# A change to a kernel

A Trainium2 kernel in Tile. Each change is traced through the code before it is run; then its result is given, and at the end why.

## The inputs

From the reference program:

~~~python
D_MODEL = 2048
BATCH = 1
SEQ = 256
DEPTH = 2
N_EVEN = (DEPTH + 1) // 2
N_ODD = DEPTH // 2
NORM_EPS = 1e-6
NEG_INF = -1e30
ROPE_THETA = 10000.0
D_FF = 4 * D_MODEL
NSA_HEADS = 8
NSA_KV_HEADS = 2
NSA_GROUP = NSA_HEADS // NSA_KV_HEADS
NSA_DH = 128
CMP_LEN = 32
CMP_STRIDE = 16
SLC_LEN = 64
SLC_TOPN = 16
WIN = 512
Q_BLOCK = 128
SLC_FORCE = 1e4
NSA_W = NSA_HEADS * NSA_DH
NSA_KV_W = NSA_KV_HEADS * NSA_DH
NSA_COLS = NSA_W + 6 * NSA_KV_W + 3 * NSA_HEADS
RW_HEADS = 16
RW_DH = 64
RW_W = RW_HEADS * RW_DH
RW_DECAY_LORA = 96
RW_A_LORA = 96
RW_G_LORA = 256
RW_LNX_EPS = 64e-5
RW_COLS = 3 * RW_W + RW_DECAY_LORA + RW_A_LORA + RW_G_LORA
LRU_W = 1024
LRU_BLOCKS = 8
LRU_BW = LRU_W // LRU_BLOCKS
CONV_W = 4
LRU_C = 8.0
HG_HEADS = 8
HG_DK = 128
HG_DV = 128
HG_KW = HG_HEADS * HG_DK
HG_VW = HG_HEADS * HG_DV
HG_CHUNK = 64
EVEN_COLS = NSA_COLS + RW_COLS
ODD_COLS = 2 * LRU_W + 2 * HG_KW + 2 * HG_VW
MIX_EVEN = NSA_W + RW_W
MIX_ODD = LRU_W + HG_VW
~~~

The reference program's inputs, by name, type and shape:

~~~text
x: float32 [1, 256, 2048]
norm_mix: float32 [2, 2048]
norm_mlp: float32 [2, 2048]
w_ff1: float32 [2, 2048, 8192]
w_ff2: float32 [2, 8192, 2048]
w_in_a: float32 [1, 2048, 6104]
w_out_a: float32 [1, 2048, 2048]
nsa_qk_gain: float32 [1, 4, 128]
nsa_cmp_w: float32 [1, 2, 32, 128, 128]
nsa_cmp_pe: float32 [1, 2, 32, 128]
rw_mu: float32 [1, 3520]
rw_w0: float32 [1, 1024]
rw_w2: float32 [1, 96, 1024]
rw_a0: float32 [1, 1024]
rw_a2: float32 [1, 96, 1024]
rw_g2: float32 [1, 256, 1024]
rw_k_k: float32 [1, 1024]
rw_k_a: float32 [1, 1024]
rw_r_k: float32 [1, 16, 64]
rw_lnx_w: float32 [1, 1024]
rw_lnx_b: float32 [1, 1024]
w_in_b: float32 [1, 2048, 6144]
w_out_b: float32 [1, 2048, 2048]
lru_conv_w: float32 [1, 4, 1024]
lru_conv_b: float32 [1, 1024]
lru_wa: float32 [1, 8, 128, 128]
lru_ba: float32 [1, 1024]
lru_wx: float32 [1, 8, 128, 128]
lru_bx: float32 [1, 1024]
lru_lambda: float32 [1, 1024]
hg_lb: float32 [2, 1024]
hg_norm: float32 [1, 1024]
~~~

## The kernel

This version passes the check below. Parts that the changes do not touch are left out, as marked.

~~~python
import math
from contextlib import ExitStack
import numpy as np
import concourse.bass as bass
import concourse.tile as tile
from concourse import mybir
from concourse._compat import with_exitstack
F32 = mybir.dt.float32
F32R = mybir.dt.float32r
U32 = mybir.dt.uint32
AF = mybir.ActivationFunctionType
ALU = mybir.AluOpType
AX = mybir.AxisListType
PSUM = bass.MemoryType.PSUM
DRAM = bass.MemoryType.DRAM
P = 128
T = 256
D = 2048
KT = D // P
NEG = -1.0e30
EPS = 1e-6
DECAY = -math.exp(-0.5)
SCALE = 128.0 ** -0.5
LN_EXP = "natural_log_exp_and_others"
_PAR = [
    ("gmix0", 16), ("gmlp0", 16), ("gmix1", 16), ("gmlp1", 16),
    ("mu", 28), ("w0", 8), ("a0", 8), ("k_k", 8), ("k_a", 8), ("r_k", 8), ("lnx_w", 8), ("lnx_b", 8),
    ("qk_gain", 4), ("pe", 64),
    ("conv_w", 32), ("conv_b", 8), ("ba", 8), ("bx", 8), ("lam", 8),
    ("lb0", 8), ("lb1", 8), ("hg_norm", 8),
]
_CON = [
    ("ident", 128), ("bones", 128), ("ones", 128), ("pair", 128),
    ("ropec", 256), ("ropes", 256), ("reset", 256), ("zd", 256), ("cadd", 32), ("cmul", 32),
    ("cropec", 32), ("cropes", 32), ("sum4", 32),
]
def _cols(spec):
    at, out = 0, {}
    for name, n in spec:
        out[name] = (at, at + n)
        at += n
    return out, at
PAR, NPAR = _cols(_PAR)
CON, NCON = _cols(_CON)
HG_LEVELS = (1, 2, 4, 8, 16, 32)
@with_exitstack
def kernel_body(
    ctx: ExitStack,
    tc: tile.TileContext,
    xT: bass.AP,
    w_in0: bass.AP,
    w_in1: bass.AP,
    w_out0: bass.AP,
    w_out1: bass.AP,
    w_ff1: bass.AP,
    w_ff2: bass.AP,
    params: bass.AP,
    consts: bass.AP,
    hgmask: bass.AP,
    rw_w2: bass.AP,
    rw_a2: bass.AP,
    rw_g2: bass.AP,
    cmp_w: bass.AP,
    lru_w: bass.AP,
    outT: bass.AP,
):
    nc = tc.nc
    V, A, M, G = nc.vector, nc.scalar, nc.tensor, nc.gpsimd
    cst = ctx.enter_context(tc.tile_pool(name="cst", bufs=1))
    wraw = ctx.enter_context(tc.tile_pool(name="wraw", bufs=4))
    wspl = ctx.enter_context(tc.tile_pool(name="wspl", bufs=2))
    big = ctx.enter_context(tc.tile_pool(name="big", bufs=4))
    ev = ctx.enter_context(tc.tile_pool(name="ev", bufs=2))
    pmm = ctx.enter_context(tc.tile_pool(name="pmm", bufs=2, space=PSUM))
    pg = ctx.enter_context(tc.tile_pool(name="pg", bufs=2, space=PSUM))
    dram = ctx.enter_context(tc.tile_pool(name="dram", bufs=1, space=DRAM))
    par = cst.tile([P, NPAR], F32, name="par")
    con = cst.tile([P, NCON], F32, name="con")
    A.preload_act_table_set(LN_EXP)
    nc.scalar.dma_start(par, params)
    def p_(name, j=None, n=1):
        a, b = PAR[name]
        return par[:, a:b] if j is None else par[:, a + j : a + j + n]
    def c_(name):
        a, b = CON[name]
        return con[:, a:b]
    ident, bones, ones = c_("ident"), c_("bones"), c_("ones")
    epst = cst.tile([P, 4], F32, name="epst")
    G.memset(epst[:, 0:1], EPS)
# ... lines 90 to 93 left out
    def bank(name, tag="ga"):
        return pg.tile([P, 512], F32, tag=tag, name=name)
    def half_of(pool, name):
        return pool.tile([P, 8, 512], F32R, tag="half", name=name)
    def operand(pool, name):
        return [t[:, k] for t in (half_of(pool, f"{name}_{h}") for h in range(2)) for k in range(8)]
    def load(src, h, name, pool=None):
        raw = (pool or wraw).tile([P, 8, P], F32, tag="raw", name=f"raw_{name}_{h}")
        nc.sync.dma_start(raw, src[:, h * 1024 : (h + 1) * 1024].rearrange("p (b c) -> p b c", c=P))
        return raw
    def split(raw, h, name):
        wh = wspl.tile([P, 8, P], F32R, tag="wh", name=f"wh_{name}_{h}")
        A.copy(wh, raw)
        wl = wspl.tile([P, 8, P], F32R, tag="wl", name=f"wl_{name}_{h}")
        V.tensor_sub(wl, raw, wh)
        return wh, wl
    def stream(src, name, pool=None):
        out = []
        for h in range(2):
            with tc.high_priority():
                out.append(split(load(src, h, name, pool if h else None), h, name))
        return out
    def behind():
        return tc.high_priority(-120)
    def mm3(ps, wh, wl, mv, first, last, folded=False):
        if folded:
            M.matmul(ps[:, :T], wh, mv[:, :T], start=first, stop=False)
            M.matmul(ps[:, :T], wh, mv[:, T:], start=False, stop=False)
        else:
            M.matmul(ps, wh, mv, start=first, stop=False)
        M.matmul(ps[:, :T], wl, mv[:, :T], start=False, stop=last)
    def narrow(name):
        ps = bank(f"nar_{name}")
        tc.keep_in_program_order(M.matmul(ps[:, 0:P], ident[0:64], ident[0:64], start=True, stop=True))
    def unit(src, mv, name, folded=False, tag=None, parts=None, pool=None, part_at=None):
        ps = bank(f"mm_{name}", tag) if tag else pmm.tile([P, 512], F32, tag="mm", name=f"mm_{name}")
        parts = parts or stream(src, name, pool)
        for k in range(KT):
            wh, wl = parts[k // 8]
            if k == part_at:
                M.matmul(ps, wh[:, k % 8], mv[k], start=False, stop=False)
                narrow(name)
                tc.keep_in_program_order(M.matmul(ps[:, :T], wl[:, k % 8], mv[k][:, :T], start=False, stop=False))
                continue
            mm3(ps, wh[:, k % 8], wl[:, k % 8], mv[k], k == 0, k == KT - 1, folded)
        return ps
    def evac(ps, name):
        t = ev.tile([P, T], F32, tag="t", name=f"t_{name}")
        s = ev.tile([P, T], F32, tag="s", name=f"s_{name}")
        with tc.high_priority():
            A.copy(t, ps[:, T:])
            V.tensor_add(s, ps[:, :T], t)
        return s
    def sigmoid(dst, src, bias=0.0):
        V.tensor_scalar(dst, src, bias, -80.0, op0=ALU.add, op1=ALU.max)
        A.activation(dst, dst, AF.Exp, scale=-1.0)
        A.activation(dst, dst, AF.Ln, bias=one_b[: dst.shape[0]])
        A.activation(dst, dst, AF.Exp, scale=-1.0)
    def act_set(name):
        return tc.keep_in_program_order(A.preload_act_table_set(name))
    def split_to(dst, src):
        A.copy(dst[:, :T], src)
        V.tensor_sub(dst[:, T:], src, dst[:, :T])
    def rsqrt_of(dst, src, scale, bias, name, pool):
        l = pool.tile([src.shape[0], src.shape[1]], F32, tag="rsl", name=f"l_{name}", bufs=2 if pool.name == "pn" else 1)
        A.activation(l, src, AF.Ln, bias=bias[: src.shape[0]], scale=scale)
        A.activation(dst, l, AF.Exp, scale=-0.5)
    def prepare(hx, j, x, gain):
        A.activation(hx[j][:, :T], x, AF.Copy, scale=p_(gain, j))
        V.scalar_tensor_tensor(hx[j][:, T:], x, p_(gain, j), hx[j][:, :T], ALU.mult, ALU.subtract)
    def square_sum(acc, j, x, name):
        if j == 0:
            A.activation(acc, x, AF.Square)
            return
        sq = ev.tile([P, T], F32, tag="sq", name=f"sq_{name}_{j}")
        A.activation(sq, x, AF.Square)
        V.tensor_add(acc, acc, sq)
    def rstd_of(acc, name):
        ps = bank(f"ms_{name}")
        M.matmul(ps[:, :T], ones, acc, start=True, stop=True)
        v = ev.tile([P, T], F32, tag="t", name=f"v_{name}")
        V.tensor_scalar(v, ps[:, :T], 1.0 / D, EPS, op0=ALU.mult, op1=ALU.add)
        r0 = ev.tile([P, T], F32, tag="s", name=f"r0_{name}")
        rsqrt_of(r0, v, 1.0, zero_b, name, ev)
        q = ev.tile([P, T], F32, tag="sq", name=f"q_{name}")
        V.tensor_mul(q, r0, r0)
        V.scalar_tensor_tensor(q, q, -0.5, v, ALU.mult, ALU.mult)
        r = ev.tile([P, T], F32, tag="rstd", name=f"rstd_{name}")
        V.scalar_tensor_tensor(r, q, 1.5, r0, ALU.add, ALU.mult)
        return r
    zer = cst.tile([P, 1], F32, name="zer")
    G.memset(zer, 0.0)
    zero_b = zer
    def norm(name):
        acc = ev.tile([P, T], F32, tag="acc", name=f"acc_{name}", bufs=1)
        hx = operand(big, f"hx_{name}")
        return acc, hx
    def touch(acc, hx, j, x, gain, name):
        prepare(hx, j, x, gain)
        square_sum(acc, j, x, name)
    def layer0_mix():
        with ExitStack() as st:
            mx = st.enter_context(tc.tile_pool(name="mx", bufs=1))
            acc, hx = norm("a0")
            rwp_d = dram.tile([P, 8, 4, 512], F32, name="rwp_d")
            pm_d = dram.tile([P, 8, 4, 2, P], F32, name="pm_d")
            wts = mx.tile([P, 8, 4], F32, name="wts", bufs=1)
            z_d = dram.tile([P, 32, 32], F32, name="z_d")
            gate = mx.tile([P, T], F32, name="gate", bufs=1)
            nb = mx.tile([P, 32, 32], F32, name="nb", bufs=1)
            yr = half_of(big, "yr")
            cw = big.tile([P, 4, 8, P], F32, tag="half", name="cw")
            def load_cw(w):
                nc.sync.dma_start(cw.rearrange("p b l e -> p b (l e)"), cmp_w[w].rearrange("b p n -> p b n"))
            with tc.tile_pool(name="pa", bufs=1) as pa:
                xi = [pa.tile([P, 8, T], F32, tag="rwp", name=f"xi_{i}", bufs=2) for i in range(2)]
                raws = []
                first = []
                with tc.high_priority(10**6):
                    for i in range(2):
                        for b in range(4):
                            nc.sync.dma_start(xi[i][:, 2 * b : 2 * b + 2], xT[:, 8 * i + 2 * b : 8 * i + 2 * b + 2])
                        raws.append(load(w_in0[0], i, "i0_0"))
                    for i in range(2):
                        raws.append(load(w_in0[1], i, "i0_1"))
                    nc.sync.dma_start(con, consts)
                    def squares(i):
                        sq = pa.tile([P, 4, T], F32, tag="pm", name=f"sq_a0_{i}", bufs=2)
                        A.activation(sq, xi[i // 2][:, 4 * (i % 2) : 4 * (i % 2) + 4], AF.Square)
                        V.tensor_add(sq[:, 0:2], sq[:, 0:2], sq[:, 2:4])
                        if i == 0:
                            V.tensor_add(acc, sq[:, 0], sq[:, 1])
                        else:
                            V.tensor_add(sq[:, 0], sq[:, 0], sq[:, 1])
                            V.tensor_add(acc, acc, sq[:, 0])
                    parts = []
                    for i in range(2):
                        for j in range(8):
                            prepare(hx, 8 * i + j, xi[i][:, j], "gmix0")
                            if j == 3:
                                parts.append(split(raws[i], i, "i0_0"))
                    first.append(unit(None, hx, "i0_0", parts=parts))
                    squares(0)
                    parts = [split(raws[2], 0, "i0_1")]
                    squares(1)
                    parts.append(split(raws[3], 1, "i0_1"))
                    first.append(unit(None, hx, "i0_1", parts=parts))
                    squares(2)
                    squares(3)
                    rstd = rstd_of(acc, "a0")
                first.append(unit(w_in0[2], hx, "i0_2", tag="ga"))
                first.append(unit(w_in0[3], hx, "i0_3", tag="gb"))
                rwkv_a(pa, gate, hx, scaled_by(rstd), rwp_d, pm_d, wts, nb, first, load_cw)
            with tc.tile_pool(name="pb", bufs=1) as pb, tc.tile_pool(name="pn", bufs=1) as pn:
                rw_solve(pb, nb, z_d)
                rwkv_b(pb, rwp_d, pm_d, z_d, wts, yr)
                kv = nsa_keys(pn, mx, hx, scaled_by(rstd), gate, cw, load_cw)
                yn = half_of(big, "yn")
                for j in range(8):
                    nsa_head(pn, mx, hx, scaled_by(rstd), kv, j, yn)
        return [t[:, k] for t in (yn, yr) for k in range(8)]
    def scaled_by(rstd, folded=False):
        def scaled(ps, out, name):
            if folded:
                with tc.high_priority():
                    V.tensor_mul(out, ps[:, :T], rstd)
            else:
                s = evac(ps, name)
                V.tensor_mul(out, s, rstd)
        return scaled
    def rwkv_a(pa, gate, hx, scaled, rwp_d, pm_d, wts, nb, first, load_cw):
        def tl(tag, shape=(P, T), bufs=1, name=None):
            return pa.tile(list(shape), F32, tag=tag, name=name or tag, bufs=bufs)
        def shifted(u, name, mu, out, rows=P):
            ub = tl("ub", (P, T + 1), 3, name=f"ub_{name}")
            G.memset(ub[:, 0:1], 0.0)
            scaled(first[u] if u < 4 else unit(w_in0[u], hx, f"i0_{u}"), ub[:, 1:], name)
            d = tl("d", bufs=2, name=f"d_{name}")
            V.tensor_sub(d[:rows], ub[:rows, 0:T], ub[:rows, 1:])
            V.scalar_tensor_tensor(out[:rows], d[:rows], p_("mu", mu)[:rows], ub[:rows, 1:], ALU.mult, ALU.add)
            return ub
        wl = tl("wl")
        ubw = shifted(0, "wl", 24, wl, 96)
        al = tl("al")
        shifted(1, "al", 25, al, 96)
        th = tl("th")
        sigmoid(gate[96:120], ubw[96:120, 1:])
        act_set("tanh_and_derivative")
        tc.keep_in_program_order(A.activation(th[:96], wl[:96], AF.Tanh))
        act_set(LN_EXP)
        sgl = tl("sgl", (P, 2, T))
# ... lines 285 to 288 left out
        for j in range(8):
            if j == 4:
                load_cw(0)
            bk_ = lambda name: bank(name, ("ga", "gb", "gc")[j % 3])
            rwp = tl("rwp", (P, 4, 512), 2, name=f"rwp_{j}")
            ar = rwp[:, :, 0:128].rearrange("p c (w t) -> p c w t", w=2)
            pm = tl("pm", (P, 4, 2, P), 2, name=f"pm_{j}")
            js = slice(j * P, (j + 1) * P)
            w2j = tl("w2j", (P, P), 2, name=f"w2_{j}")
            nc.scalar.dma_start(w2j[:96], rw_w2[:, js])
            a2j = tl("a2j", (P, P), 2, name=f"a2_{j}")
            nc.scalar.dma_start(a2j[:96], rw_a2[:, js])
            ps = bk_(f"lora_{j}")
            M.matmul(ps[:, :T], w2j[:96], th[:96], start=True, stop=True)
            sg = tl("sg", bufs=2, name=f"sg_{j}")
            sigmoid(sg, ps[:, :T], bias=p_("w0", j))
            ps2 = bk_(f"lora2_{j}")
            M.matmul(ps2[:, :T], a2j[:96], al[:96], start=True, stop=True)
            aa = tl("aa", bufs=2, name=f"aa_{j}")
            sigmoid(aa, ps2[:, :T], bias=p_("a0", j))
            cs = tl("cs", bufs=2, name=f"cs_{j}")
            V.tensor_tensor_scan(cs, c_("reset"), sg, 0.0, ALU.mult, ALU.add)
# ... lines 311 to 316 left out
            A.activation(wx, cs, AF.Exp, scale=DECAY)
            A.copy(wts[:, j], w.rearrange("p (c t) -> p c t", c=4)[:, :, 63])
            r = tl("r", bufs=2, name=f"r_{j}")
            shifted(4 + 3 * j, f"r{j}", j, r)
# ... lines 321 to 326 left out
            with behind():
# ... lines 328 to 334 left out
                rs = tl("rs", name=f"krs_{j}")
                rsqrt_of(rs, ssm, 1.0, zero_b, f"k{j}", pa)
                kkn = tl("kkn", name=f"kkn_{j}")
                V.scalar_tensor_tensor(kkn, k, p_("k_k", j), rs, ALU.mult, ALU.mult)
# ... lines 339 to 350 left out
                V.scalar_tensor_tensor(rk, r, p_("r_k", j), kf, ALU.mult, ALU.mult)
                psb = bk_(f"bon_{j}")
                M.matmul(psb[:, :T], bones, rk, start=True, stop=True)
                bv = tl("kf", name=f"bv_{j}")
                V.tensor_mul(bv, psb[:, :T], v)
                g2j = tl("g2j", (P, 2, P), 2, name=f"g2_{j}")
                nc.scalar.dma_start(g2j, rw_g2[:, :, j * P : (j + 1) * P])
                psg = bk_(f"gg_{j}")
                for i in range(2):
                    M.matmul(psg[:, :T], g2j[:, i], sgl[:, i], start=i == 0, stop=i == 1)
                pg4 = psg[:, :T].rearrange("p (c t) -> p c t", c=4)
                A.activation(rwp[:, :, 448:512], pg4, AF.Copy, scale=p_("lnx_w", j))
                V.scalar_tensor_tensor(
# ... lines 364 to 366 left out
                for c in range(4):
                    M.transpose(ptv[:, c * P : (c + 1) * P], vb[:, c * 64 : c * 64 + P], ident)
                    M.transpose(ptb[:, c * P : (c + 1) * P], bk[:, c], ident)
                A.copy(rwp[:, :, 256:384], ptv.rearrange("p (c t) -> p c t", c=4))
                A.copy(rwp[:, :, 128:256], ptb.rearrange("p (c t) -> p c t", c=4))
                pps = [bk_(f"pair_{j}_{q}") for q in range(2)]
                for c in range(4):
# ... lines 374 to 376 left out
                for q in range(2):
                    V.tensor_mul(
                        pm[:, :, q], pps[q].rearrange("p (s t) -> p s t", s=4),
                        c_("pair")[:, None, :].to_broadcast([P, 4, P]))
                G.dma_start(pm_d[:, j], pm)
                for i in range(2):
                    G.dma_start(
                        nb[i * 64 + j * 8 : i * 64 + j * 8 + 8],
                        pm_d[32 * i : 32 * i + 32, j, :, :, 32 * i : 32 * i + 32].rearrange("s c h t -> (c h) s t"))
                G.dma_start(rwp_d[:, j], rwp)
    def rw_solve(pb, nb, z_d):
        for s in range(1, 31):
            n = 31 - s
            tmp = pb.tile([P, 2, T], F32, tag="y", name=f"ztmp_{s}")
            tv = tmp.rearrange("p r t -> p (r t)")[:, : s * n].rearrange("p (r t) -> p r t", t=n)
            V.tensor_mul(
                tv, nb[:, 0:s, s : s + 1].to_broadcast([P, s, n]),
                nb[:, s : s + 1, s + 1 : 32].to_broadcast([P, s, n]))
            V.tensor_add(nb[:, 0:s, s + 1 : 32], nb[:, 0:s, s + 1 : 32], tv)
        G.memset(nb.rearrange("p r t -> p (r t)")[:, 0 : 1024 : 33], 1.0)
        G.dma_start(z_d, nb)
    def rwkv_b(pb, rwp_d, pm_d, z_d, wts, yr):
        def tl(tag, shape, bufs=1, name=None):
            return pb.tile(list(shape), F32, tag=tag, name=name or tag, bufs=bufs)
# ... lines 401 to 406 left out
        def chunk(c, b):
            inv, xv, s = inv_[b], xv_[b], s_[b]
            js = slice(4 * b, 4 * b + 4)
            n_ = f"{c}_{b}"
            inv8 = inv.rearrange("p (j q) t -> p j q t", q=2)
            for i in range(2):
                for q in range(2):
                    G.dma_start(inv8[32 * i : 32 * i + 32, :, q, 32 * i : 32 * i + 32], zv[i, c, q, :, js])
            pm = tl("pm", (P, 4, 2, P), 2, name=f"pmc_{n_}")
            G.dma_start(pm, pm_d[:, js, c])
            rw = tl("rw", (P, 4, 512), 2, name=f"rw_{n_}")
            G.dma_start(rw, rwp_d[:, js, c])
            G.memset(rw[0:64, :, 256:384], 0.0)
            pm8 = pm.rearrange("p j q t -> p (j q) t")
            zat = tl(f"zat{b}", (64, 8, 32), name=f"zat_{n_}")
            V.transpose(zat[0:32], inv[0:32, :, 0:32])
            psh = bank(f"psh_{n_}")
            for n in range(8):
                M.matmul(psh[32:64, n * 32 : (n + 1) * 32], pm8[0:32, n, 32:64], zat[0:32, n], start=True, stop=True)
            A.copy(zat[32:64].rearrange("p n t -> p (n t)"), psh[32:64, 0:256])
            yield
            psf = bank(f"psf_{n_}")
            for n in range(8):
                M.matmul(psf[0:32, n * 32 : (n + 1) * 32], zat[32:64, n], inv[32:64, n, 32:64], start=True, stop=True)
            A.copy(inv[0:32, :, 32:64], psf[0:32, 0:256].rearrange("p (n t) -> p n t", n=8))
            ac, rc, uv = rw[:, :, 0:64], rw[:, :, 64:128], rw[:, :, 256:384]
            yield
            psx = bank(f"psx_{n_}")
            for r in range(4):
                if c:
                    M.matmul(psx[0:64, r * P : (r + 1) * P], ac[:, r], s[:, r], start=True, stop=False)
                for h in range(2):
                    M.matmul(psx[0:64, r * P + h * 64 : r * P + h * 64 + 64], pm[:, r, h, 0:64],
                             uv[:, r, h * 64 : h * 64 + 64], start=c == 0, stop=c == 0 or h == 1)
            A.copy(xv[0:64].rearrange("p r t -> p (r t)"), psx[0:64])
            yield
            psu = bank(f"psu_{n_}")
            for r in range(4):
                for h in range(2):
# ... lines 446 to 458 left out
            if c < 3:
                yield
                pss = bank(f"pss_{n_}")
                for r in range(4):
                    for h in range(2):
                        M.matmul(pss[h * 64 : h * 64 + 64, r * 64 : r * 64 + 64],
                                 rw[:, r, 128 + h * 64 : 128 + h * 64 + 64], uv[:, r, h * 64 : h * 64 + 64], start=True, stop=True)
                for h in range(2):
                    hs = slice(h * 64, h * 64 + 64)
                    sd, pd = s[hs, :, h * 64 : h * 64 + 64], pss[hs, 0:T].rearrange("p (r t) -> p r t", r=4)
                    if c:
                        V.tensor_add(sd, sd, pd)
                    V.tensor_mul(sd, sd if c else pd, wts[hs, js, c : c + 1].to_broadcast([64, 4, 64]))
            yield
            pmn = bank(f"pmn_{n_}")
            M.matmul(pmn[:, 0:T], bones, y, start=True, stop=True)
            V.scalar_tensor_tensor(y, pmn[:, 0:T], -1.0 / 64, y, ALU.mult, ALU.add)
            sq = tl(f"ysq{b}", (P, T), name=f"ysq_{n_}")
            A.activation(sq, y, AF.Square)
            yield
            pvr = bank(f"pvr_{n_}")
            M.matmul(pvr[:, 0:T], bones, sq, start=True, stop=True)
            rs = tl(f"ysq{b}", (P, T), name=f"yrs_{n_}")
            rsqrt_of(rs, pvr[:, 0:T], 1.0 / 64, eps_ln, f"y{n_}", pb)
            V.tensor_mul(y, y, rs)
            y4 = y.rearrange("p (r t) -> p r t", r=4)
            V.tensor_mul(y4, y4, rw[:, :, 448:512])
            V.tensor_add(y4, y4, rw[:, :, 384:448])
            cs = slice(c * 64, c * 64 + 64)
            A.copy(yr[:, js, cs], y4)
            V.tensor_sub(yr[:, js, T + c * 64 : T + c * 64 + 64], y4, yr[:, js, cs])
        for c in range(4):
            halves = [chunk(c, b) for b in range(2)]
            while halves:
                halves = [h for h in halves if next(h, 1) is None]
    def norm_rope(u, gain, pool, out, cos, sin, tag, name):
        w = u.shape[1]
        def tl(tag):
            return pool.tile([P, w], F32, tag=tag, name=f"{tag}_{name}", bufs=2)
        sq = tl("nsq")
        A.activation(sq, u, AF.Square)
        ps = bank(f"nr_{name}", tag)
        M.matmul(ps[:, 0:w], ones, sq, start=True, stop=True)
        rs = tl("nrs")
        rsqrt_of(rs, ps[:, 0:w], 1.0 / 128, eps_n, name, pool)
        un = tl("nun")
        V.scalar_tensor_tensor(un, u, p_("qk_gain", gain), rs, ALU.mult, ALU.mult)
        V.tensor_mul(rs[64:128], un[0:64], sin[0:64])
        V.tensor_mul(rs[0:64], un[64:128], sin[64:128])
        V.tensor_mul(un, un, cos)
        if len(out.shape) == 3:
            un, rs = (t.rearrange("p (g n) -> p g n", g=out.shape[1]) for t in (un, rs))
        V.tensor_add(out, un, rs)
    def nsa_keys(pn, mx, hx, scaled, gate, cw, load_cw):
        def tl(tag, shape=(P, T), bufs=1, name=None):
            return pn.tile(list(shape), F32, tag=tag, name=name or tag, bufs=bufs)
        gt = tl("gt", (P, 2, 24))
        pgt = bank("gt", "gc")
        for i in range(2):
            M.transpose(pgt[:, 32 * i : 32 * i + 24], gate[96:120, i * P : (i + 1) * P], ident[96:120, 96:120])
        A.copy(gt, pgt[:, 0:64].rearrange("p (i n) -> p i n", i=2)[:, :, 0:24])
        kcat = tl("kcat", (P, 2, 528))
        vt = tl("vt", (P, 2, 2, 2, P))
# ... lines 522 to 526 left out
        us = [mx.tile([P, 2, 16, 16], F32, tag="cmpu", name=f"cmpu_{w}", bufs=2) for w in range(2)]
# ... lines 528 to 560 left out
        for w in range(2):
            if w == 0:
                compress(0)
            for g in range(2):
                u = mx.tile([P, T], F32, tag="nu", bufs=3, name=f"ku_{w}_{g}")
# ... lines 566 to 570 left out
            for g in range(2):
                u = mx.tile([P, T], F32, tag="nu", bufs=3, name=f"vu_{w}_{g}")
# ... lines 573 to 579 left out
    def nsa_head(pn, mx, hx, scaled, kv, h, yn):
# ... lines 581 to 583 left out
        def tl(tag, shape=(P, T), bufs=1, name=None):
            return pn.tile(list(shape), F32, tag=tag, name=f"{tag}_{h}" if name is None else name, bufs=bufs)
        u = mx.tile([P, T], F32, tag="nu", bufs=3, name=f"qu_{h}")
# ... lines 587 to 637 left out
    def layer1_mix(hx, rstd, ym):
        scaled = scaled_by(rstd)
        with ExitStack() as st:
            hp = st.enter_context(tc.tile_pool(name="hp", bufs=1))
            hgmk = hp.tile([P, 7, P], F32, name="hgmk")
            nc.scalar.dma_start(hgmk, hgmask)
            lw = hp.tile([P, 2, 8, P], F32, name="lw")
            nc.scalar.dma_start(lw, lru_w)
            prm = hp.tile([P, 8, 8], F32, name="prm")
# ... lines 647 to 677 left out
            at = [hp.tile([P, 384], F32, name=f"at{i}") for i in range(2)]
# ... lines 679 to 684 left out
    def hgrn_head(hp, h, hx, scaled, ym, hgmk, prm, at):
        gt = ("ga", "gb", "gc")[h % 3]
        def bk_(name):
            return bank(name, gt)
        def tl(tag, shape=(P, T), bufs=1, name=None):
            return hp.tile(list(shape), F32, tag=tag, name=name, bufs=bufs)
# ... lines 691 to 782 left out
    def lru_group(hp, grp, hx, scaled, ym, lw, prm):
        def tl(tag, shape=(P, T), bufs=4, name=None):
            return hp.tile(list(shape), F32, tag=tag, name=name, bufs=bufs)
        js = range(4 * grp, 4 * grp + 4)
        xc, rr, ii, tt, gate = {}, {}, {}, {}, {}
# ... lines 788 to 824 left out
        for j in js:
# ... lines 826 to 829 left out
            V.tensor_tensor_scan(xc[j], a, t, 0.0, ALU.mult, ALU.add)
            V.tensor_mul(gate[j], gate[j], xc[j])
            split_to(ym[j], gate[j])
    def out_proj(xs, w_out, ym, order, acc, hx, gain, name):
        for o, half in enumerate(order):
            for c2 in range(8):
                parts = stream(w_out[half, c2], f"{name}_{half}_{c2}")
                for x in range(2):
                    c = 2 * c2 + x
                    ps = pmm.tile([P, 512], F32, tag="mm", name=f"mm_{name}_{half}_{c}")
                    wh, wl = parts[x]
                    for k in range(8):
                        mm3(ps, wh[:, k], wl[:, k], ym[half * 8 + k], k == 0, k == 7, o == 1)
                    if o == 0:
                        s = evac(ps, f"{name}_{half}_{c}")
                        V.tensor_add(xs[:, c], xs[:, c], s)
                    else:
                        with tc.high_priority():
                            V.tensor_add(xs[:, c], xs[:, c], ps[:, :T])
                        touch(acc, hx, c, xs[:, c], gain, name)
    def mlp(layer, xs, hx, rstd, nxt, zp, zraw):
        z = {}
        def up(q):
            zq = z[q] = operand(big if q % 2 == 0 else zp, f"z_{layer}_{q}")
            for k in range(KT):
                n = f"f1_{layer}_{q}_{k}"
                s = evac(unit(w_ff1[layer, q * KT + k], hx, n, pool=zraw, part_at=4 if q == 0 and k == 1 else None), n)
                V.tensor_mul(s, s, rstd)
                V.scalar_tensor_tensor(s, s, 0.0, s, ALU.max, ALU.mult)
                split_to(zq[k], s)
        def down(q):
            for c in range(KT):
                n = f"f2_{layer}_{q}_{c}"
                s = evac(unit(w_ff2[layer, q, c], z[q], n, pool=zraw), n)
                V.tensor_add(xs[:, c], xs[:, c], s)
                if q == 3:
                    nxt(c)
# ... lines 867 to 875 left out
    xpool = ctx.enter_context(tc.tile_pool(name="xpool", bufs=1))
    xs = xpool.tile([P, KT, T], F32, name="xs")
    for i in range(4):
        nc.sync.dma_start(xs[:, 4 * i : 4 * i + 4], xT[:, 4 * i : 4 * i + 4])
    acc, hx = norm("m0")
    out_proj(xs, w_out0, ym, (1, 0), acc, hx, "gmlp0", "o0")
    rstd = rstd_of(acc, "m0")
    with tc.tile_pool(name="zp0", bufs=2) as zp, tc.tile_pool(name="zraw0", bufs=4) as zraw:
        nacc = []
        def next0(c):
            if c == 0:
                nacc.extend(norm("a1"))
            touch(nacc[0], nacc[1], c, xs[:, c], "gmix1", "a1")
        mlp(0, xs, hx, rstd, next0, zp, zraw)
    acc, hx = nacc
    rstd = rstd_of(acc, "a1")
    ym = operand(big, "ym1")
    layer1_mix(hx, rstd, ym)
    acc, hx = norm("m1")
    out_proj(xs, w_out1, ym, (1, 0), acc, hx, "gmlp1", "o1")
    rstd = rstd_of(acc, "m1")
    with tc.tile_pool(name="zp1", bufs=2) as zp, tc.tile_pool(name="zraw1", bufs=4) as zraw:
        mlp(1, xs, hx, rstd, lambda c: nc.sync.dma_start(outT[:, c], xs[:, c]), zp, zraw)
def _chunks(w):
    k, n = w.shape
    return np.ascontiguousarray(w.reshape(k // P, P, n // P, P).transpose(2, 1, 0, 3)).reshape(n // P, P, k)
def _vec(v):
    return np.asarray(v).reshape(-1, P).T
def _padded(w):
    return np.concatenate([w, np.zeros((w.shape[0], P - w.shape[1]), w.dtype)], axis=1)
def _layout(i):
    f32 = np.float32
    a = {k: np.asarray(v) for k, v in i.items()}
    out = {}
    out["xT"] = np.ascontiguousarray(a["x"][0].T.reshape(KT, P, T).transpose(1, 0, 2))
    w = a["w_in_a"][0]
    nsa, rw = w[:, :2584], w[:, 2584:]
    lora = rw[:, 3072:]
    cols = [
        _padded(np.concatenate([lora[:, 0:96], nsa[:, 2560:2584]], axis=1)),
        _padded(lora[:, 96:192]),
        lora[:, 192:448],
    ]
    cols.append(rw[:, :3072].reshape(D, 3, 8, P).transpose(0, 2, 1, 3).reshape(D, 3072))
    kv = nsa[:, 1024:2560].reshape(D, 6, 256)
    cols += [kv[:, n] for n in (0, 1, 2, 3, 4, 5)]
    cols.append(nsa[:, :1024])
    out["w_in0"] = _chunks(np.concatenate(cols, axis=1))
    w = a["w_in_b"][0]
    hg = w[:, 2048:].reshape(D, 4, 8, P).transpose(0, 2, 1, 3).reshape(D, 4096)
    lru = w[:, :2048].reshape(D, 2, 8, P)[:, ::-1].transpose(0, 2, 1, 3).reshape(D, 2048)
    out["w_in1"] = _chunks(np.concatenate([hg, lru], axis=1))
    def outp(w):
        return np.ascontiguousarray(
            w.reshape(2, 8, P, 8, 2, P).transpose(0, 3, 2, 4, 1, 5)).reshape(2, 8, P, D)
    out["w_out0"] = outp(a["w_out_a"][0])
    out["w_out1"] = outp(a["w_out_b"][0])
    out["w_ff1"] = np.stack([_chunks(a["w_ff1"][l]) for l in range(2)])
    out["w_ff2"] = np.stack([np.stack([_chunks(a["w_ff2"][l, q * D : (q + 1) * D]) for q in range(4)]) for l in range(2)])
    par = np.zeros((P, NPAR), f32)
    def put(name, m):
        s, e = PAR[name]
        assert m.shape == (P, e - s), (name, m.shape)
        par[:, s:e] = m
# ... lines 940 to 943 left out
    z32 = np.zeros((32,), f32)
    put("mu", _vec(np.concatenate([mu[:3072], mu[3072:3168], z32, mu[3168:3264], z32, mu[3264:]])))
    for n, k in (("w0", "rw_w0"), ("a0", "rw_a0"), ("k_k", "rw_k_k"), ("k_a", "rw_k_a"), ("r_k", "rw_r_k"),
                 ("lnx_w", "rw_lnx_w"), ("lnx_b", "rw_lnx_b"), ("conv_b", "lru_conv_b"), ("ba", "lru_ba"),
                 ("bx", "lru_bx"), ("lam", "lru_lambda"), ("hg_norm", "hg_norm"), ("qk_gain", "nsa_qk_gain"),
# ... lines 949 to 953 left out
    con = np.zeros((P, NCON), f32)
    def cput(name, m):
        s, e = CON[name]
        con[: m.shape[0], s:e] = m
# ... lines 958 to 963 left out
    def rope(pos):
        inv = (f32(10000.0) ** (-(np.arange(0, 128, 2, dtype=f32) / f32(128)))).astype(f32)
        ang = pos.astype(f32)[:, None] * inv[None, :]
        return np.cos(ang).astype(f32), np.sin(ang).astype(f32)
# ... lines 968 to 980 left out
    cput("cropec", np.tile(c.T, (2, 2)))
    cput("cropes", np.tile(np.concatenate([s.T, -s.T]), (1, 2)))
# ... lines 983 to 992 left out
    cw = a["nsa_cmp_w"][0].reshape(2, 4, 8, P, P).transpose(0, 1, 3, 2, 4)
# ... lines 994 to 996 left out
_INS = ["xT", "w_in0", "w_in1", "w_out0", "w_out1", "w_ff1", "w_ff2", "params", "consts", "hgmask",
        "rw_w2", "rw_a2", "rw_g2", "cmp_w", "lru_w"]
def kernel(**inputs):
# ... lines 1000 to 1004 left out
    for name in _INS:
        arr = np.ascontiguousarray(laid[name])
        arrays[f"in_{name}_dram"] = arr
        args.append(nc.dram_tensor(f"in_{name}_dram", arr.shape, mybir.dt.from_np(arr.dtype), kind="ExternalInput").ap())
    args.append(nc.dram_tensor("out_0_dram", (P, KT, T), F32, kind="ExternalOutput").ap())
# ... lines 1010 to 1015 left out
~~~

## The check

Each version is built for the chip and then run in the instruction-level simulator with its race detector on. The run must end, and the outputs must be finite and agree with the reference within bounds. A version can fail by a data race, a semaphore race, a deadlock, NaN or inf, wrong values, a read of memory that it has not written, or a refusal by the build. The simulator fills memory that was never written with NaN and refuses most reads of bytes that still belong to an earlier tile. Tile gives a tile its slot at its first write; tiles of one tag take their slots in the order in which the code first writes them, while other ready work may be reordered; a deadlock over slots is found when the kernel is built. The race detector takes semaphore waits and drains, with what follows from them, as order. Queue order serves between TensorE's matmuls and transposes, except in the row-tile case below; on another engine it does not order a compute instruction's write after an earlier compute instruction's read, whatever the distance. It also counts as data races, when nothing orders them, two engines on one PSUM bank and 32-partition quadrant, reads included; two matmuls from different row tiles of one tiling mode into one bank and quadrant; and two Pool instructions in which different Q7 cores both read or both write the same 16 partitions, the cores being counted from each operand's start partition. A wait on an engine's compute instruction covers its earlier compute instructions. Most reads of SBUF or PSUM bytes last written under another tensor's name are refused, padding included.

## Change 1, to the kernel above

~~~diff
--- before.py
+++ after.py
@@ -1,5 +1,6 @@
 import math
 from contextlib import ExitStack
+from itertools import chain
 import numpy as np
 import concourse.bass as bass
 import concourse.tile as tile
@@ -43,6 +44,7 @@
 PAR, NPAR = _cols(_PAR)
 CON, NCON = _cols(_CON)
 HG_LEVELS = (1, 2, 4, 8, 16, 32)
+NFIRST = 6
 @with_exitstack
 def kernel_body(
     ctx: ExitStack,
@@ -97,9 +99,10 @@
         return pool.tile([P, 8, 512], F32R, tag="half", name=name)
     def operand(pool, name):
         return [t[:, k] for t in (half_of(pool, f"{name}_{h}") for h in range(2)) for k in range(8)]
+    last_load = [None]
     def load(src, h, name, pool=None):
         raw = (pool or wraw).tile([P, 8, P], F32, tag="raw", name=f"raw_{name}_{h}")
-        nc.sync.dma_start(raw, src[:, h * 1024 : (h + 1) * 1024].rearrange("p (b c) -> p b c", c=P))
+        last_load[0] = nc.sync.dma_start(raw, src[:, h * 1024 : (h + 1) * 1024].rearrange("p (b c) -> p b c", c=P))
         return raw
     def split(raw, h, name):
         wh = wspl.tile([P, 8, P], F32R, tag="wh", name=f"wh_{name}_{h}")
@@ -122,19 +125,11 @@
         else:
             M.matmul(ps, wh, mv, start=first, stop=False)
         M.matmul(ps[:, :T], wl, mv[:, :T], start=False, stop=last)
-    def narrow(name):
-        ps = bank(f"nar_{name}")
-        tc.keep_in_program_order(M.matmul(ps[:, 0:P], ident[0:64], ident[0:64], start=True, stop=True))
-    def unit(src, mv, name, folded=False, tag=None, parts=None, pool=None, part_at=None):
+    def unit(src, mv, name, folded=False, tag=None, parts=None, pool=None):
         ps = bank(f"mm_{name}", tag) if tag else pmm.tile([P, 512], F32, tag="mm", name=f"mm_{name}")
         parts = parts or stream(src, name, pool)
         for k in range(KT):
             wh, wl = parts[k // 8]
-            if k == part_at:
-                M.matmul(ps, wh[:, k % 8], mv[k], start=False, stop=False)
-                narrow(name)
-                tc.keep_in_program_order(M.matmul(ps[:, :T], wl[:, k % 8], mv[k][:, :T], start=False, stop=False))
-                continue
             mm3(ps, wh[:, k % 8], wl[:, k % 8], mv[k], k == 0, k == KT - 1, folded)
         return ps
     def evac(ps, name):
@@ -168,8 +163,8 @@
         sq = ev.tile([P, T], F32, tag="sq", name=f"sq_{name}_{j}")
         A.activation(sq, x, AF.Square)
         V.tensor_add(acc, acc, sq)
-    def rstd_of(acc, name):
-        ps = bank(f"ms_{name}")
+    def rstd_of(acc, name, tag="ga"):
+        ps = bank(f"ms_{name}", tag)
         M.matmul(ps[:, :T], ones, acc, start=True, stop=True)
         v = ev.tile([P, T], F32, tag="t", name=f"v_{name}")
         V.tensor_scalar(v, ps[:, :T], 1.0 / D, EPS, op0=ALU.mult, op1=ALU.add)
@@ -204,19 +199,31 @@
             yr = half_of(big, "yr")
             cw = big.tile([P, 4, 8, P], F32, tag="half", name="cw")
             def load_cw(w):
-                nc.sync.dma_start(cw.rearrange("p b l e -> p b (l e)"), cmp_w[w].rearrange("b p n -> p b n"))
+                with tc.issue_after(last_load[0].ins):
+                    nc.sync.dma_start(cw.rearrange("p b l e -> p b (l e)"), cmp_w[w].rearrange("b p n -> p b n"))
             with tc.tile_pool(name="pa", bufs=1) as pa:
                 xi = [pa.tile([P, 8, T], F32, tag="rwp", name=f"xi_{i}", bufs=2) for i in range(2)]
+                w_k = w_in0[0:NFIRST].rearrange("n p m -> (n p m)").rearrange("(k p c) -> k p c", k=KT, p=P)
+                first = [
+                    pmm.tile([P, 512], F32, tag="mm", name=f"mm_i0_{u}") if u < 2 else bank(f"mm_i0_{u}", ("ga", "gb", "gc")[(u - 2) % 3])
+                    for u in range(NFIRST)
+                ]
+                wrm = pa.tile([P, P], F32, name="wrm")
+                V.memset(wrm, 0.0)
+                pw = bank("warm", "gc")
                 raws = []
-                first = []
+                anchor = None
                 with tc.high_priority(10**6):
-                    for i in range(2):
-                        for b in range(4):
-                            nc.sync.dma_start(xi[i][:, 2 * b : 2 * b + 2], xT[:, 8 * i + 2 * b : 8 * i + 2 * b + 2])
-                        raws.append(load(w_in0[0], i, "i0_0"))
-                    for i in range(2):
-                        raws.append(load(w_in0[1], i, "i0_1"))
-                    nc.sync.dma_start(con, consts)
+                    for k in range(KT):
+                        if k % 2 == 0:
+                            nc.sync.dma_start(xi[k // 8][:, k % 8 : k % 8 + 2], xT[:, k : k + 2])
+                        raw = wraw.tile([P, 8, P], F32, tag="raw", name=f"raw_i0_f{k}")
+                        nc.sync.dma_start(raw[:, :NFIRST], w_k[k].rearrange("p (b c) -> p b c", c=P))
+                        raws.append(raw)
+                        if k == 9:
+                            nc.sync.dma_start(con, consts)
+                    for i in range(16):
+                        M.matmul(pw[:, :P], wrm, wrm, start=True, stop=True)
                     def squares(i):
                         sq = pa.tile([P, 4, T], F32, tag="pm", name=f"sq_a0_{i}", bufs=2)
                         A.activation(sq, xi[i // 2][:, 4 * (i % 2) : 4 * (i % 2) + 4], AF.Square)
@@ -226,24 +233,20 @@
                         else:
                             V.tensor_add(sq[:, 0], sq[:, 0], sq[:, 1])
                             V.tensor_add(acc, acc, sq[:, 0])
-                    parts = []
-                    for i in range(2):
-                        for j in range(8):
-                            prepare(hx, 8 * i + j, xi[i][:, j], "gmix0")
-                            if j == 3:
-                                parts.append(split(raws[i], i, "i0_0"))
-                    first.append(unit(None, hx, "i0_0", parts=parts))
-                    squares(0)
-                    parts = [split(raws[2], 0, "i0_1")]
-                    squares(1)
-                    parts.append(split(raws[3], 1, "i0_1"))
-                    first.append(unit(None, hx, "i0_1", parts=parts))
-                    squares(2)
-                    squares(3)
-                    rstd = rstd_of(acc, "a0")
-                first.append(unit(w_in0[2], hx, "i0_2", tag="ga"))
-                first.append(unit(w_in0[3], hx, "i0_3", tag="gb"))
-                rwkv_a(pa, gate, hx, scaled_by(rstd), rwp_d, pm_d, wts, nb, first, load_cw)
+                    for k in range(KT):
+                        prepare(hx, k, xi[k // 8][:, k % 8], "gmix0")
+                        wh = wspl.tile([P, 8, P], F32R, tag="wh", name=f"wh_i0_f{k}")
+                        ins = A.copy(wh[:, :NFIRST], raws[k][:, :NFIRST])
+                        anchor = anchor or ins.ins
+                        wl = wspl.tile([P, 8, P], F32R, tag="wl", name=f"wl_i0_f{k}")
+                        V.tensor_sub(wl[:, :NFIRST], raws[k][:, :NFIRST], wh[:, :NFIRST])
+                        for u in range(NFIRST):
+                            mm3(first[u], wh[:, u], wl[:, u], hx[k], k == 0, k == KT - 1)
+                        if k % 4 == 3:
+                            squares(k // 4)
+                    rstd = rstd_of(acc, "a0", "gc")
+                first.append(unit(w_in0[NFIRST], hx, f"i0_{NFIRST}", tag="gb"))
+                rwkv_a(pa, gate, hx, scaled_by(rstd), rwp_d, pm_d, wts, nb, first, load_cw, anchor)
             with tc.tile_pool(name="pb", bufs=1) as pb, tc.tile_pool(name="pn", bufs=1) as pn:
                 rw_solve(pb, nb, z_d)
                 rwkv_b(pb, rwp_d, pm_d, z_d, wts, yr)
@@ -261,13 +264,13 @@
                 s = evac(ps, name)
                 V.tensor_mul(out, s, rstd)
         return scaled
-    def rwkv_a(pa, gate, hx, scaled, rwp_d, pm_d, wts, nb, first, load_cw):
+    def rwkv_a(pa, gate, hx, scaled, rwp_d, pm_d, wts, nb, first, load_cw, anchor):
         def tl(tag, shape=(P, T), bufs=1, name=None):
             return pa.tile(list(shape), F32, tag=tag, name=name or tag, bufs=bufs)
         def shifted(u, name, mu, out, rows=P):
             ub = tl("ub", (P, T + 1), 3, name=f"ub_{name}")
             G.memset(ub[:, 0:1], 0.0)
-            scaled(first[u] if u < 4 else unit(w_in0[u], hx, f"i0_{u}"), ub[:, 1:], name)
+            scaled(first[u] if u < len(first) else unit(w_in0[u], hx, f"i0_{u}"), ub[:, 1:], name)
             d = tl("d", bufs=2, name=f"d_{name}")
             V.tensor_sub(d[:rows], ub[:rows, 0:T], ub[:rows, 1:])
             V.scalar_tensor_tensor(out[:rows], d[:rows], p_("mu", mu)[:rows], ub[:rows, 1:], ALU.mult, ALU.add)
@@ -295,9 +298,10 @@
             pm = tl("pm", (P, 4, 2, P), 2, name=f"pm_{j}")
             js = slice(j * P, (j + 1) * P)
             w2j = tl("w2j", (P, P), 2, name=f"w2_{j}")
-            nc.scalar.dma_start(w2j[:96], rw_w2[:, js])
             a2j = tl("a2j", (P, P), 2, name=f"a2_{j}")
-            nc.scalar.dma_start(a2j[:96], rw_a2[:, js])
+            with tc.issue_after(anchor):
+                nc.scalar.dma_start(w2j[:96], rw_w2[:, js])
+                nc.scalar.dma_start(a2j[:96], rw_a2[:, js])
             ps = bk_(f"lora_{j}")
             M.matmul(ps[:, :T], w2j[:96], th[:96], start=True, stop=True)
             sg = tl("sg", bufs=2, name=f"sg_{j}")
@@ -354,7 +358,8 @@
                 bv = tl("kf", name=f"bv_{j}")
                 V.tensor_mul(bv, psb[:, :T], v)
                 g2j = tl("g2j", (P, 2, P), 2, name=f"g2_{j}")
-                nc.scalar.dma_start(g2j, rw_g2[:, :, j * P : (j + 1) * P])
+                with tc.issue_after(anchor):
+                    nc.scalar.dma_start(g2j, rw_g2[:, :, j * P : (j + 1) * P])
                 psg = bk_(f"gg_{j}")
                 for i in range(2):
                     M.matmul(psg[:, :T], g2j[:, i], sgl[:, i], start=i == 0, stop=i == 1)
@@ -414,8 +419,10 @@
                     G.dma_start(inv8[32 * i : 32 * i + 32, :, q, 32 * i : 32 * i + 32], zv[i, c, q, :, js])
             pm = tl("pm", (P, 4, 2, P), 2, name=f"pmc_{n_}")
             G.dma_start(pm, pm_d[:, js, c])
-            rw = tl("rw", (P, 4, 512), 2, name=f"rw_{n_}")
-            G.dma_start(rw, rwp_d[:, js, c])
+            rw = tl("rw", (P, 4, 384), 2, name=f"rw_{n_}")
+            G.dma_start(rw, rwp_d[:, js, c, 0:384])
+            gb = tl("gb", (P, 4, 128), 2, name=f"gb_{n_}")
+            G.dma_start(gb, rwp_d[:, js, c, 384:512])
             G.memset(rw[0:64, :, 256:384], 0.0)
             pm8 = pm.rearrange("p j q t -> p (j q) t")
             zat = tl(f"zat{b}", (64, 8, 32), name=f"zat_{n_}")
@@ -482,15 +489,16 @@
             rsqrt_of(rs, pvr[:, 0:T], 1.0 / 64, eps_ln, f"y{n_}", pb)
             V.tensor_mul(y, y, rs)
             y4 = y.rearrange("p (r t) -> p r t", r=4)
-            V.tensor_mul(y4, y4, rw[:, :, 448:512])
-            V.tensor_add(y4, y4, rw[:, :, 384:448])
+            V.tensor_mul(y4, y4, gb[:, :, 64:128])
+            V.tensor_add(y4, y4, gb[:, :, 0:64])
             cs = slice(c * 64, c * 64 + 64)
             A.copy(yr[:, js, cs], y4)
             V.tensor_sub(yr[:, js, T + c * 64 : T + c * 64 + 64], y4, yr[:, js, cs])
-        for c in range(4):
-            halves = [chunk(c, b) for b in range(2)]
-            while halves:
-                halves = [h for h in halves if next(h, 1) is None]
+        halves = [chain.from_iterable(chunk(c, b) for c in range(4)) for b in range(2)]
+        for _ in range(4):
+            next(halves[0])
+        while halves:
+            halves = [h for h in halves if next(h, 1) is None]
     def norm_rope(u, gain, pool, out, cos, sin, tag, name):
         w = u.shape[1]
         def tl(tag):
@@ -853,7 +861,7 @@
             zq = z[q] = operand(big if q % 2 == 0 else zp, f"z_{layer}_{q}")
             for k in range(KT):
                 n = f"f1_{layer}_{q}_{k}"
-                s = evac(unit(w_ff1[layer, q * KT + k], hx, n, pool=zraw, part_at=4 if q == 0 and k == 1 else None), n)
+                s = evac(unit(w_ff1[layer, q * KT + k], hx, n, pool=zraw), n)
                 V.tensor_mul(s, s, rstd)
                 V.scalar_tensor_tensor(s, s, 0.0, s, ALU.max, ALU.mult)
                 split_to(zq[k], s)
@@ -920,7 +928,10 @@
     kv = nsa[:, 1024:2560].reshape(D, 6, 256)
     cols += [kv[:, n] for n in (0, 1, 2, 3, 4, 5)]
     cols.append(nsa[:, :1024])
-    out["w_in0"] = _chunks(np.concatenate(cols, axis=1))
+    cols = np.concatenate(cols, axis=1)
+    w_in0 = _chunks(cols)
+    w_in0[:NFIRST] = cols[:, : NFIRST * P].reshape(NFIRST, P, D)
+    out["w_in0"] = w_in0
     w = a["w_in_b"][0]
     hg = w[:, 2048:].reshape(D, 4, 8, P).transpose(0, 2, 1, 3).reshape(D, 4096)
     lru = w[:, :2048].reshape(D, 2, 8, P)[:, ::-1].transpose(0, 2, 1, 3).reshape(D, 2048)
~~~

### Trace

1. The diff, hunk by hunk.
 - Import of `chain`; new constant `NFIRST = 6`.
 - `load` records its sync DMA in `last_load[0]`.
 - `narrow` and `part_at` are removed. `rstd_of` takes a PSUM tag.
 - `load_cw` gets an `issue_after` edge.
 - `w_k` is a DRAM view of units 0 to 5. Six accumulators use tags mm, mm, ga, gb, gc, ga. `wrm` and the bank `warm` (gc) are added.
 - 16 raws of [128, 6, 128] replace the per-unit loads, with a k-outer loop over six banks.
 - `first` reaches seven entries, and `shifted` tests `len(first)`.
 - The w2, a2 and g2 loads on the scalar queue get an edge behind `anchor`.
 - `chunk`: `rw` shrinks to 384 columns, and the new `gb` takes 128.
 - The chunk driver becomes two `chain.from_iterable` iterators, one pre-advanced by four.
 - `_layout` stores `w_in0[:6]` in natural row order.

2. Layout. 2048 x 768 = 1,572,864 elements = 6 x 128 x 2048, so the reshape fits. `w_k` has c = 1,572,864 / (16 x 128) = 768. Row k·128+p of `cols` lands at `w_k[k][p]`, which matches `hx[k]` partition p, because `xT` uses the same k, p split. Column b·128+c is unit b. At k = 0, 7 and 15 the indices stay inside the view. Closed.

3. Can 16 raws pass through four slots? Raw 4 needs raw 0 released. Its readers are `A.copy(wh[:, :NFIRST], raws[k]...)` and `V.tensor_sub(wl...)`. These need only raw 0, the wspl slots and banks, none of which depends on raw 4. Other ready work may overtake the blocked DMA. The load of `con` is traced behind raw 9, and its first reader here is `rstd_of`, after k = 15. Reads cover only planes 0 to 5 of `raw`, `wh` and `wl`, all of which are written. Closed.

4. PSUM slots. mm: units 0 and 1. ga: 2 and 5. gb: 3. gc: `warm` (first written by the 16 matmuls), then unit 4. That makes seven banks. `ms_a0` in gc takes the slot of `warm`, which nothing reads. Unit 6 takes the second gb, so eight banks are in use.
 At j = 0 the lora tiles use ga. Unit 2 should be evacuated in left-out lines 285 to 288, and slots come from a free set. Unit 5 may stay live while the other ga slot cycles. No fault is shown.

5. Accumulation. `mm3(first[u], ..., k == 0, k == KT - 1)` opens one group per bank. The Trainium skill's PSUM page says a first matmul clears written bits over its own 2 KiB bank and quadrants. Interleaving six banks therefore clears no neighbour's bits. `warm` multiplies `wrm`, which `V.memset(wrm, 0.0)` writes. Closed.

6. Ordering edges. At j = 4 `last_load[0]` was set by an earlier traced `unit`; the cw DMA follows an older sync DMA, so no backward edge appears. `anchor` is the k = 0 `A.copy`, before every w2, a2 and g2 load. The removed `narrow` wrote a bank that nothing read, and the ordinary `mm3` at k = 4 issues the same two data matmuls. Closed.

7. `rw` and `gb`. Old: 2 x 4 x 512 x 4 = 16,384 B. New: 2 x 4 x 384 x 4 + 2 x 4 x 128 x 4 = 16,384 B. `gb[:, :, 64:128]` is old 448:512 and `gb[:, :, 0:64]` is old 384:448. Printed reads of `rw` end at 384. Lines 446 to 458 are left out.

8. The driver:
 `halves = [chain.from_iterable(chunk(c, b) for c in range(4)) for b in range(2)]`.
 When is `b` read? The inner generator expression evaluates `range(4)` at once, but evaluates `chunk(c, b)` only when the chain asks for an item. `chain.from_iterable` asks for nothing at construction. Both inner generators close over the single cell of `b` belonging to the list comprehension. After the comprehension ends, that cell holds 1.
 The first `next(halves[0])` therefore calls `chunk(0, 1)`, not `chunk(0, 0)`. The second chain also calls `chunk(0, 1)`. Every later call has b = 1: c = 1, 2, 3 on both chains. The old loop used a list comprehension `[chunk(c, b) for b in range(2)]`, which bound b at each call.

9. What b = 1 leaves out. `js = slice(4 * b, 4 * b + 4)` is 4:8 every time. The printed writers of `yr` are `A.copy(yr[:, js, cs], y4)` and `V.tensor_sub(yr[:, js, T + c * 64 : ...], ...)`. They cover planes 4 to 7, twice. Planes 0 to 3 get no writer. `layer0_mix` returns `[t[:, k] for t in (yn, yr) for k in range(8)]`, so operands 8 to 11 are those planes. `out_proj(xs, w_out0, ym, (1, 0), ...)` starts with half = 1 and feeds `ym[half * 8 + k]` for k = 0, plane 0 of `yr`, to its very first matmul.

10. Could those bytes hold something legal? Tag `half` in `big` has four slots: two for hx, one for `cw` (first written at j = 4), one for `yr` (first written in `rwkv_b`). hx is still read by the NSA heads, and `cw` is still needed in `nsa_keys`. `yr` thus takes the fourth, which no earlier tile wrote. The read is of never-written SBUF, which the simulator holds as NaN. Only a write to `yr` in left-out lines could alter this; 401 to 406 set up `inv_`, `xv_`, `s_` and `zv` by their later use.

11. Does the doubled b = 1 stop the build earlier? `pm`, `rw` and `gb` have two slots and at most two live tiles. `zat1` and `ysq1` have one slot, but the four-segment offset keeps their live spans apart. The allocation of `y` is left out. If it has one slot per b, the leading chain's new y may be traced before the trailing chain's last reads of the old one. Those reads need only the other ga bank and their own tiles, so ready work can drain them. A deadlock is possible but not shown. The shared `s_[1]` also mixes two recurrences, a value fault that comes behind the missing planes.

12. Weighing. The front rewrite closes. The late-bound `b` is certain on every schedule: heads of half 0 are never computed, and the first out-projection matmul reads unwritten planes of `yr`. This would be met before any comparison of values. E is the near alternative, and D is the smaller one. The forecast is a read of memory never written.

Verdict before the run: it reads memory that it has not written, or goes out of bounds (chance of passing: 3 in 100).

### Result

The version read memory that it had not written, or went out of bounds.

~~~text
RuntimeError: Attempt to read data for sbuf tensor yr_101 (id: 16) accessed memory that's uninitialized
~~~

## Trying a fix

Steps 8 to 10 found it: both chains call `chunk` with b = 1, so planes 0 to 3 of `yr`, the tensor named `yr_101` in the message, stay unwritten until read. The repair must bind b per chain while still creating the chunks lazily.

~~~diff
--- before.py
+++ after.py
@@ -495,5 +495,5 @@
             A.copy(yr[:, js, cs], y4)
             V.tensor_sub(yr[:, js, T + c * 64 : T + c * 64 + 64], y4, yr[:, js, cs])
-        halves = [chain.from_iterable(chunk(c, b) for c in range(4)) for b in range(2)]
+        halves = [chain.from_iterable(map(chunk, range(4), [b] * 4)) for b in range(2)]
         for _ in range(4):
             next(halves[0])
~~~

`[b] * 4` is evaluated while the list is built, so the chains carry b = 0 and b = 1 and all eight planes of `yr` get written. The four-segment lead stays. Chunks now start in the order (0,0), (0,1), (1,0), so the two slots of `pm`, `rw` and `gb` turn over with the tiles of each half. The remaining risk is a fault behind the unwritten read: the left-out allocation of `y`, or an order in lines 446 to 458. A pass is likely. Chance of passing: 87 in 100.

The patched version passed the check.

The run confirms that giving each chain its own `b` ends the read of unwritten `yr`, and it met no fault behind it; the patched version was not run on a chip. This cures the fault and gives up no part of the change. One claim is false: "must bind b per chain while still creating the chunks lazily". `chunk` contains `yield`, so an eager `chunk(c, b)` starts no body, and a list would also serve. The doubts about `y` and lines 446 to 458 rested on left-out lines.

## Why change 1 failed

The rule is a Python one and comes from the code: a generator expression evaluates its first iterable when it is built, but looks up an outer variable in its element, here `b` in `chunk(c, b)`, only when an item is requested. The older `[chunk(c, b) for b in range(2)]` called `chunk` at each `b`, which protected the passing kernel. By the code a chip would be harmed too: planes 0 to 3 would hold stale bytes, and half 0 would never be computed (not run).

The trace in hindsight. The forecast was right and by the true cause. Steps 8 and 9 decided it. One false phrase in step 1: "16 raws of [128, 6, 128]"; the tiles are [128, 8, 128] with six planes written, as step 3 allows. Step 4 on unit 2 and step 10 on `inv_`, `xv_`, `s_` rested on left-out lines. The result settles step 11's doubt: this version was built, so no slot deadlock arose. The mixed use of `s_[1]` named there is absent from the patched version, where each chain has its own `b`. The patched version keeps every other line of the change, so its pass agrees with steps 2 to 7 for the simulator, though no run tested those hunks alone.

To carry over. When eager calls in a comprehension are turned into a lazy generator inside an outer loop, evaluate by hand which value each loop variable has at the first `next`, then check that every slice of the output still has a writer.
